# A change to a kernel

A Trainium2 kernel in Tile. Each change is traced through the code before it is run; then its result is given, and at the end why.

## The inputs

From the reference program:

~~~python
D_MODEL = 1024
BATCH = 1
SEQ = 256
DEPTH = 2
CTX_LEN = 256
GRID_W = 64
N_MIXERS = 3
E_BRANCH = 2 * D_MODEL
MLA_HEADS = D_MODEL // 64
MLA_NOPE = 128
MLA_ROPE = 64
MLA_V = 128
MLA_WIDTH = MLA_HEADS * MLA_V
MLA_Q_RANK = D_MODEL // 4
MLA_KV_RANK = D_MODEL // 8
MLA_SPLITS = (MLA_Q_RANK, MLA_Q_RANK + MLA_KV_RANK, MLA_Q_RANK + MLA_KV_RANK + MLA_ROPE)
MLA_IN = MLA_Q_RANK + MLA_KV_RANK + MLA_ROPE + MLA_WIDTH
ROPE_BASE = 10000.0
Q_BLOCK = 128
S5_GROUP = 16
S5_GROUPS = E_BRANCH // S5_GROUP
S5_STATE = 64
S5_CHUNK = 128
DT_MIN = 0.001
DT_MAX = 0.1
CONV_WIDTH = 31
CONV_PAD = CONV_WIDTH // 2
DEEPNORM_ALPHA = (2.0 * DEPTH) ** 0.25
DEEPNORM_BETA = (8.0 * DEPTH) ** -0.25
NORM_EPS = 1e-6
DEPTH_2 = 1
CHUNK = 64
LEFT_CHUNKS = 8
HEAD_DIM = 64
N_HEADS_A = 8
N_HEADS_B = 8
WIDTH_A = N_HEADS_A * HEAD_DIM
WIDTH_B = N_HEADS_B * HEAD_DIM
MAX_REL = 128
N_REL = 2 * MAX_REL + 1
QUERY_BLOCK = 128
D_FF = 2816
CONV_WIDTH_2 = 3
EPS = 1e-6
def setup_inputs(seed=0):
    out = dict(first_inputs(seed))
    for name, value in second_inputs(seed + 1).items():
        if name != "x":
            out[name + "_2"] = value
    return out
def setup_inputs(seed=0):
    import zlib
    import numpy as np
    out = dict(_drawn_inputs(seed))
    spreads = {}
    factors = {'ctx': 8.0,
     'c_ctx': 6.617,
     'b_mod': 8.0,
     'mla_w_in': 2.807,
     'mla_q_norm': 8.0,
     'mla_kv_norm': 8.0,
     'mla_w_uq': 6.922,
     'mla_w_uk': 7.618,
     'mla_w_uv': 2.925,
     'mla_w_out': 3.103,
     's5_w_in': 3.854,
     's5_lam_re': 64.0,
     's5_lam_im': 64.0,
     's5_log_dt': 64.0,
     's5_b_re': 64.0,
     's5_b_im': 64.0,
     's5_c_re': 64.0,
     's5_c_im': 64.0,
     's5_d': 4.21,
     's5_w_glu': 3.796,
     's5_b_glu': 8.0,
     's5_w_out': 3.754,
     'norm1_g_2': 5.758,
     'q_norm_g_2': 8.0,
     'k_norm_g_2': 8.0,
     'rel_bias_2': 3.764,
     'norm2_g_2': 3.782,
     'ffn_conv_b_2': 7.822}
    for name, (base, spread) in spreads.items():
        noise = np.random.default_rng([zlib.crc32(name.encode()), seed]).standard_normal(out[name].shape)
        drawn = base * np.exp(spread * noise) if base else spread * noise
        out[name] = __import__('jax').numpy.asarray(drawn.astype(out[name].dtype))
    for name, factor in factors.items():
        out[name] = (out[name] * factor).astype(out[name].dtype)
    return out
~~~

## The kernel

This version passes the check below. Parts that the changes do not touch are left out, as marked.

~~~python
import math
from contextlib import ExitStack
import numpy as np
import concourse.bass as bass
import concourse.bacc as bacc
import concourse.tile as tile
from concourse import mybir
from concourse.bass_utils import run_bass_kernel_spmd
F32 = mybir.dt.float32
F32R = mybir.dt.float32r
AF = mybir.ActivationFunctionType
ALU = mybir.AluOpType
AX = mybir.AxisListType
PSUM = bass.MemoryType.PSUM
DRAM = bass.MemoryType.DRAM
P = 128
D = 1024
KT = 8
NL = 256
NT = 512
HM = 16
ALPHA = 4.0 ** 0.25
EPS = 1e-6
MLA_SCALE = 192.0 ** -0.5
TWO_PI = 2.0 * math.pi
# ... lines 26 to 29 left out
ROUND = 1.5 * 2.0 ** 23
V_COND, V_BMOD, V_LN, V_NRM, V_QN, V_KVN = 0, 16, 64, 96, 112, 114
V_DSK, V_BGLU, V_QG, V_KG, V_CW, V_CB, V_END = 115, 147, 179, 180, 181, 313, 357
C_ID, C_BLK, C_TRI, C_CAU, C_COS, C_SIN, C_DG, C_END = 0, 128, 256, 384, 512, 768, 1024, 1040
PRE_LATE = 1
SUM_LAST = 2
WARM = (0, 0, 0, 0)
FR = 4
FRT = ("raw", "whi", "wlo", "raw")
FRK = (range(7), range(7, 8))
RAW_TILES = (8, 12, 9, 13, 10, 14, 11, 15)
RAW_TAGS = ("raw", "whi")
RUNS = (4,)
X2A = 4
FILLS = (3, 1, 2, 0, 1, 1, 0, 1, 1, 1, 1)
LNA = True
LNC = 2
NR = 2
TPM = (1, 2, 3, 4)
TOEP = 0
ZGM = 6
PREM = (1, 1, 1, 1, 1, 1, 0, 0)
HLL = False
NAT = (6, 8)
X1L = True
RK = ((0,0,None),(0,0,8),(1,0,None),(1,0,8))
TA = (4, 0, 5, 1, 6, 2, 7, 3)
RQ_AT = 10
ORD = ("p", "d", "s")
KS = (0, 0)
KVP = True
HALVES = ("T0", "K4", 0, "B", 1, "B", 2, "B", 3, "X", "B", "T1")
S5_LATE = 16
LATE_AT = ()
SL1 = 1
SL2 = 1
GREST = 3
KB = 2
FIRST_OUT = 2
GFIRST = 1
GPACE = 12
BOTH = False
UB = True
TZ = 2
S5_EARLY = 10
S5_SPLIT = range(2, 8)
GLU_PLAIN = 3
GLU_EARLY = 6
S5_UNITS = ((0,), (1,), (2,), (3,))
S5_PLAN = [("sums",0),("sums",1,(0,38)),("sums",2,(0,25),(1,25)),("sums",3,(1,25),(2,25)),("direct",0,4),("gates",0,5),("outputs",0,4),("scan",(1,13),(3,13)),("direct",4,8),("gates",5,13),("outputs",4,8),("direct",8,12),("scan",(2,38),(3,38)),("y",0,2),("gates",13,16),("outputs",8,12),("direct",12,16),("scan",(3,12)),("y",2,3),("glu",0,2),("outputs",12,16),("y",3,4),("glu",2,6)]
def _token_order():
    s, c = np.meshgrid(np.arange(4), np.arange(64), indexing="ij")
    return (4 * c + s).reshape(-1)
def _constants():
    tok = _token_order()
    pos_r, pos_c = tok // 64, tok % 64
    inv = np.float32(10000.0) ** (-np.arange(16, dtype=np.float32) / np.float32(16))
    ar = (pos_r[:, None].astype(np.float32) * inv).astype(np.float32)
    ac = (pos_c[:, None].astype(np.float32) * inv).astype(np.float32)
    ang = np.concatenate([ar, ar, ac, ac], axis=1)
    sign = np.concatenate([-np.ones(16), np.ones(16), -np.ones(16), np.ones(16)])
    cos = np.cos(ang.astype(np.float64)).T
    sin = (np.sin(ang.astype(np.float64)) * sign).T
    i = np.arange(P)
    c = np.zeros((P, C_END), np.float32)
    c[:, C_ID:C_ID + P] = np.eye(P)
    c[:, C_BLK:C_BLK + P] = (i[:, None] // 64 == i[None, :] // 64) / 64.0
    c[:, C_TRI:C_TRI + P] = i[:, None] >= i[None, :]
# ... lines 98 to 103 left out
def _feat(v):
    return np.asarray(v).reshape(-1, P).T
def _tiles(w, mb, ks=8):
    k, m = w.shape
    t = w.reshape(k // (P * ks), ks, P, m // mb, mb)
    return np.ascontiguousarray(t.transpose(3, 0, 2, 1, 4)).reshape(-1, P, ks * mb)
# ... lines 110 to 116 left out
    def mod_cols(l, j):
        return a["w_mod"][l][:, j * 512:(j + 1) * 512]
# ... lines 119 to 179 left out
class Builder:
    def __init__(self, tc, A, out, dbg=None):
        self.tc, self.nc, self.A, self.out = tc, tc.nc, A, out
        self.dbg = dbg or {}
        self.n = 0
    def t(self, pool, shape, dt=F32, tag=None, bufs=None):
        self.n += 1
        name = f"{tag or 'x'}_{self.n}"
        return pool.tile(list(shape), dt, name=name, tag=tag or name, bufs=bufs)
    def ps(self, tag="a", shape=(P, 512), dt=F32):
        return self.t(self.psp, shape, dt, tag, {"a": 4, "b": 2, "c": 2}[tag])
    def dump(self, name, ap):
        if name in self.dbg:
            self.nc.sync.dma_start(out=self.dbg[name], in_=ap)
    def mm(self, out, l, r, start, stop):
        self.last = self.ins(self.nc.tensor.matmul(out, l, r, start=start, stop=stop))
    @staticmethod
    def ins(x):
        return getattr(x, "ins", x)
    def mm3(self, out, l, r, start, stop):
        self.mm(out, l[0], r[0], start, False)
        self.mm(out, l[0], r[1], False, False)
        self.mm(out, l[1], r[0], False, stop)
    def split(self, hi, lo, src):
        self.nc.scalar.copy(hi, src)
        return self.tt(lo, src, hi.bitcast(F32), ALU.subtract)
    def stream(self, src, n):
        nc = self.nc
        raw = self.t(self.wp, [P, n], F32, "raw", 3)
        self.load = self.ins(nc.sync.dma_start(out=raw, in_=src))
        hi = self.t(self.wp, [P, n], F32R, "whi", 3)
        lo = self.t(self.wp, [P, n], F32R, "wlo", 3)
        self.split(hi, lo, raw)
        return hi, lo
    def unit(self, name, i, ks, mb):
        hi, lo = self.stream(self.A[name][i], ks * mb)
        v = lambda x: x.rearrange("p (k m) -> p k m", k=ks)
        return v(hi), v(lo)
    def linear(self, ps, name, i0, nu, ks, x, tok, start=True, stop=True, u0=0):
        for u in range(nu):
            hi, lo = self.unit(name, i0 + u, ks, P)
            for k in range(ks):
                kk = (u0 + u) * ks + k
                self.mm3(ps, (hi[:, k], lo[:, k]), (x[0][:, kk, tok], x[1][:, kk, tok]),
                         start and u == 0 and k == 0, stop and u == nu - 1 and k == ks - 1)
    def linear32(self, ps, name, i, x, tok):
        for _ in self.linears32([ps], name, [i], x, tok):
            pass
    def linears32(self, ps, name, ms, x, tok):
        raw = []
        for i in ms:
            raw.append(self.t(self.wp, [P, KT, P], F32, "raw", 3))
            self.nc.sync.dma_start(out=raw[-1].rearrange("p k m -> p (k m)"), in_=self.A[name][i])
        for k in range(KT):
            for w, p in zip(raw, ps):
                self.mm(p, w[:, k], x[:, k, tok], k == 0, k == KT - 1)
            yield
    def tt(self, out, a, b, op):
        return self.ins(self.nc.vector.tensor_tensor(out, a, b, op=op))
    def rstd(self, out, src, eps):
        if self.cols(out) > NL:
            self.nc.scalar.activation(out, src, AF.Ln, bias=eps)
            self.nc.scalar.activation(out, out, AF.Exp, scale=-0.5)
        else:
            self.nc.scalar.activation(out, src, AF.Sqrt, bias=eps)
            self.nc.vector.reciprocal(out, out)
    @staticmethod
    def cols(ap):
        return math.prod(ap.shape[1:])
    def early_table(self, pool, n, after):
        w = self.t(pool, [P, 1], F32, "warm", 1)
        self.nc.scalar.activation(w, after, AF.Ln if n > NL else AF.Sqrt, scale=0.0, bias=self.eps)
    def run(self):
        tc, nc = self.tc, self.nc
        with ExitStack() as es:
            self.cp = es.enter_context(tc.tile_pool(name="cst", bufs=1))
            self.wp = es.enter_context(tc.tile_pool(name="wts", bufs=3))
            self.big = es.enter_context(tc.tile_pool(name="big", bufs=1))
            self.psp = es.enter_context(tc.tile_pool(name="ps", bufs=1, space=PSUM))
            self.dp = es.enter_context(tc.tile_pool(name="dr", bufs=1, space=DRAM))
            self.consts()
            self.scratch()
            pool = lambda n, side=None: tc.tile_pool(name=n, bufs=1, side=side, reuse_waits="tile")
# ... lines 263 to 278 left out
    def s16(self, shape, dt=F32):
        return self.t(self.big, shape, dt, "s16", 5)
# ... lines 281 to 299 left out
    def scratch(self):
        d = lambda shape, n: self.t(self.dp, shape, F32, n)
        self.BTd = d([16, P, 1024], "BTd")
        self.CCd = d([16, P, 1024], "CCd")
        self.Kd = d([P, 16, 112], "Kd")
        self.Td = d([P, 64, 64], "Td")
        self.To = d([P, 64, 64], "To")
        self.FEd = d([P, 2304], "FEd")
        self.LAd = d([P, 24, P], "LAd")
        self.sgd = d([16, P, NL], "sgd")
        self.ud = d([P, 16, 4, P], "ud")
        self.yd = d([P, 16, 4, 64], "yd")
    def mod_steps(self, g):
        nc = self.nc
        ps = self.ps("a")
# ... lines 315 to 335 left out
        yield
    def mod_first(self, hf):
        nc = self.nc
        ps = self.ps("b")
# ... lines 340 to 351 left out
        for b in range(4):
            nc.tensor.transpose(pt[:, b].rearrange("p a b -> p (a b)"), rows[:, b * P:(b + 1) * P], self.ident)
        m = self.mod0.rearrange("p b (j h) r -> p b j h r", h=2)[:, :, :, hf]
        bias = self.vec[:, V_BMOD:V_BMOD + 16].rearrange("p (b j h) -> p b j h", b=4, h=2)[:, :, :, hf]
        self.tt(m, pt[:, :, 0:2, 0:2], bias.unsqueeze(3).to_broadcast([P, 4, 2, 2]), ALU.add)
        self.tt(m, m, pt[:, :, 2:4, 0:2], ALU.add)
        nc.vector.tensor_scalar(m[:, :, 1], m[:, :, 1], 1.0, None, op0=ALU.add)
        yield
    def region1(self, pool):
        self.mods = [self.t(self.cp, [P, 4, 4, 2]) for _ in range(3)]
        self.mod0, self.modg, self.mod1 = self.mods
        with pool("l0t") as self.l0t, pool("keep") as keep:
            with pool("pre0") as pre:
                FE, L4 = self.s5_factors(keep, pre)
                gates = self.mla_in()
                next(gates)
            with pool("pre1") as pre:
                bg = self.s5_pre(FE, self.pre_tiles(pre), 0, S5_EARLY)
                next(bg)
                next(bg)
                next(bg)
                with self.tc.issue_after(self.first_loads):
                    self.nc.sync.dma_start(out=self.FEd[:, :2048], in_=FE.rearrange("p f r g s -> p (f r g s)"))
                    self.nc.sync.dma_start(out=self.FEd[:, 2048:], in_=L4.rearrange("p r g -> p (r g)"))
                for m in range(HM - GREST):
                    next(gates)
                    if m * (S5_EARLY - 3) // GPACE != (m + 1) * (S5_EARLY - 3) // GPACE:
                        next(bg, None)
                for _ in bg:
                    pass
        return gates
    @staticmethod
    def sh(m, kt, r):
        return m[:, kt % 4, kt // 4, r:r + 1]
    @staticmethod
    def sc(m, kt, r):
        return m[:, kt % 4, 2 + kt // 4, r:r + 1]
    def gt(self, l, kt, r):
        return self.modg[:, kt % 4, 2 * l + kt // 4, r:r + 1]
    def rope(self, pool, out, x, tag, bufs=2):
        nc = self.nc
        cos = self.cst[:, C_COS:C_COS + NL]
        sin = self.cst[:, C_SIN:C_SIN + NL]
        r = self.t(pool, [P, NL], F32, tag, bufs)
        nc.vector.stream_shuffle(r, x, [j + 16 if j < 16 else j - 16 for j in range(32)])
        self.tt(r, r, sin, ALU.mult)
        self.tt(out, x, cos, ALU.mult)
        self.tt(out, out, r, ALU.add)
    def mla_in(self):
# ... lines 401 to 405 left out
        al = slice(0, NT)
        def ready(hf):
            kts = range(4 * hf, 4 * hf + 4)
            for kt in kts:
                for r in range(2):
                    sl = slice(r * NL, (r + 1) * NL)
                    nc.vector.tensor_scalar(xT[:, kt, sl], xT[:, kt, sl], self.sc(self.mod0, kt, r), self.sh(self.mod0, kt, r),
                                            op0=ALU.mult, op1=ALU.add)
            for kt in kts:
                self.h_last = self.split(hh[:, kt], hl[:, kt], xT[:, kt])
        def load(hf):
            for kt in range(4 * hf, 4 * hf + 4):
                nc.sync.dma_start(out=xT[:, kt], in_=self.A["xT"][:, kt])
        def half(ps, i, hf, plain=False):
            w = self.A["w_in1"][i][:, 512 * hf:512 * hf + 512]
            if plain:
                raw = self.t(self.wp, [P, 512], F32, "raw", 3)
# ... lines 423 to 425 left out
            for k in range(4):
                kk, c = 4 * hf + k, slice(k * P, (k + 1) * P)
                if plain:
                    self.mm(ps, raw[:, c], xT[:, kk], kk == 0, kk == KT - 1)
                else:
                    self.mm3(ps, (hi[:, c], lo[:, c]), (hh[:, kk], hl[:, kk]), kk == 0, kk == KT - 1)
        self.gates = [self.s16([P, 8, NT]) for _ in range(2)]
        first = [self.ps() for _ in range(4)]
        with self.in_order(*ORD):
            fm = [self.mod_first(hf) for hf in range(2)]
            self.keep_busy(self.ones[256], KS[0])
            for _ in range(4):
                next(fm[0])
                self.keep_busy(self.ones[256], KS[1])
            load(0)
            for op in HALVES:
                if op == "T0":
                    next(fm[0])
                    self.tables()
                    ready(0)
                elif op == "B":
                    next(fm[1])
                elif op[:1] == "K" if isinstance(op, str) else False:
                    self.keep_busy(self.ones[256], int(op[1:]))
                elif op == "X":
                    load(1)
                elif op == "T1":
                    next(fm[1])
                    ready(1)
                else:
                    half(first[op], op, 0, KVP and op == 0)
        mk = lambda shape: (self.t(l0, shape, F32R), self.t(l0, shape, F32R))
        self.ckv = mk([P, NT])
        self.V = mk([P, 4, P])
        self.qn = mk([P, 2, NT])
        self.kr = mk([P, NT])
        tmp = self.t(self.l0t, [P, NT], F32, "ltmp", 5)
        half(first[0], 0, 1, True)
        kv = self.t(self.l0t, [P, NT], F32, "ltmp", 5)
# ... lines 465 to 477 left out
        for j in range(2):
# ... lines 479 to 484 left out
            self.mm(pss, self.ones[256], sq, j == 0, j == 1)
            qs.append(q)
        rs = self.t(self.l0t, [P, NT], F32, "ltmp", 5)
        self.rstd(rs, pss, self.eps)
# ... lines 489 to 492 left out
        ps = first[3]
# ... lines 494 to 501 left out
        for m in range(HM):
            ps = self.ps()
            self.linear(ps, "w_in1", 4 + m, 1, KT, h, al)
            nc.scalar.activation(self.gates[m // 8][:, m % 8], ps, AF.Silu)
            yield
    def mla_heads(self, rest):
# ... lines 508 to 557 left out
            def rotary(ps, x, q, keys, stop):
                self.mm(ps, x[:, q], self.kr[0][:, keys], False, False)
                self.mm(ps, x[:, q], self.kr[1][:, keys], False, stop)
# ... lines 561 to 588 left out
        def values(h):
            pt_l, pt_c = st.pop(("pt", h))
            po = self.ps("a")
            for k in range(4):
                self.mm3(po[:, lat], (self.V[0][:, k], self.V[1][:, k]), (pt_l[0][:, k], pt_l[1][:, k]), k == 0, k == 3)
            for k in range(2):
                self.mm3(po[:, cx], (self.V[0][:, 2 + k], self.V[1][:, 2 + k]), (pt_c[0][:, k], pt_c[1][:, k]), k == 0, k == 1)
            o = pair([P, NT], "o", 2)
            self.split(o[0], o[1], po)
            st["o", h] = o
        def outputs(h):
            if h < 0:
                return
# ... lines 602 to 633 left out
    def softmax(self, pool, ps, n, scale, tag, bufs=2):
        nc = self.nc
        st = self.t(pool, [P, 4], F32, "st", 6)
        p = self.t(pool, [P, n], F32, tag, bufs)
        nc.vector.tensor_reduce(st[:, 0:1], ps, axis=AX.X, op=ALU.max)
        nc.vector.tensor_scalar(st[:, 1:2], st[:, 0:1], -scale, None, op0=ALU.mult)
        nc.scalar.activation(p, ps, AF.Exp, bias=st[:, 1:2], scale=scale, accum_out=st[:, 2:3])
        nc.vector.reciprocal(st[:, 3:4], st[:, 2:3])
        nc.vector.tensor_scalar(p, p, st[:, 3:4], None, op0=ALU.mult)
        return p
    def sums(self, pool, n, mean, tag="q", bufs=2, last=1):
        nc = self.nc
        pm = self.ps("b", (P, n)) if mean else None
# ... lines 647 to 649 left out
        def add(kt, z):
            sq = acc[0] if kt == 0 else self.t(pool, [P, n], F32, tag, bufs)
            nc.scalar.activation(sq, z, AF.Square)
            for i, (p, x) in list(enumerate(((pq, sq), (pm, z))[:1 + mean]))[::-1]:
                if 0 < kt < m:
                    self.tt(acc[i], first[0] if i and kt == 1 else acc[i], x, ALU.add)
                if kt >= m - 1:
                    self.mm(p, self.ones[1024], x if kt >= m else acc[i], kt == m - 1, kt == KT - 1)
            if kt == 0:
                first.append(z)
            if kt == KT - 2:
                self.early_table(pool, n, z[:, 0:1])
        first = []
        return add, pm, pq
    def keep_busy(self, x, n):
        if n:
            ps = self.ps("c", (P, x.shape[1]))
            for _ in range(n):
                self.mm(ps, self.ones[1024], x, True, True)
    def in_order(self, *engines):
        e = mybir.EngineType
        return self.tc.manual_schedule(engines={dict(v=e.DVE, s=e.Activation, g=e.Pool, p=e.PE, d=e.SP)[x] for x in engines})
# ... lines 672 to 702 left out
    def out_first(self):
        self.pp = [self.ps() for _ in range(2)]
        for i in range(2):
            self.linear(self.pp[i], "w_out1", 2 * i, 1, 8, self.acts[0], slice(0, NT), True, False)
    def mla_out(self, pool):
# ... lines 708 to 711 left out
        FE = self.t(tmp, [P, 2, 2, P, 4])
# ... lines 713 to 719 left out
        GB = self.t(tmp, [P, KT, 4])
# ... lines 721 to 725 left out
        def scaled(kt):
            nc.scalar.activation(zG[:, kt, :NL], z[:, kt, :NL], AF.Copy, scale=G[:, kt, 0:1])
            nc.vector.tensor_scalar(zG[:, kt, NL:], z[:, kt, NL:], G[:, kt, 1:2], None, op0=ALU.mult)
# ... lines 729 to 754 left out
        def each(kt):
            b, c = slice(0, NL), slice(NL, NT)
            nc.scalar.activation(z2[:, kt, c], z[:, kt, c], AF.Identity, scale=G[:, kt, 1:2], bias=Bt[:, kt, 1:2])
            self.h1_last = self.ins(nc.vector.tensor_scalar(
                z2[:, kt, b], z[:, kt, b], G[:, kt, 0:1], Bt[:, kt, 0:1], op0=ALU.mult, op1=ALU.add))
        z2 = self.s16([P, KT, NT])
# ... lines 761 to 765 left out
        def extra(i):
            for k in range(KT):
                self.mm(px[:, i], ws[i][:, k], GB[:, k], k == 0, k == KT - 1)
        with self.tc.issue_after(self.last):
            for i, k0, k1 in RK:
                if k1 is None:
# ... lines 772 to 791 left out
        rs, mu = self.layernorm(tmp, z, pm, pq, NT, each, normed)
        for i in range(len(NAT), NR):
            normed(rs, mu, i)
        room.close()
        for kt in range(KT):
            with self.tc.issue_after(self.h1_last) if X1L else ExitStack():
                nc.scalar.activation(self.x1[:, kt], z[:, kt, :NL], AF.Identity, scale=lng(0, kt), bias=lnb(0, kt))
        z = z2
        self.h1 = z
        self.dump("x1", self.x1)
    def s5_factors(self, keep, pre):
        nc = self.nc
        FE = self.t(keep, [P, 2, 2, P, 4])
        Fm, Em = FE[:, 0], FE[:, 1]
        lam = self.t(pre, [P, 3, P])
        nc.sync.dma_start(out=lam, in_=self.A["lam"])
        new = lambda: self.t(pre, [P, P], F32, "sp", 14)
        ts = lambda o, i, a, b, p, q: nc.vector.tensor_scalar(o, i, a, b, op0=p, op1=q)
        re, dt, x, th = new(), new(), new(), new()
# ... lines 811 to 820 left out
        ts(d, em, -1.0, 1.0, ALU.mult, ALU.add)
        nc.vector.reciprocal(d, d)
        nc.vector.scalar_tensor_tensor(em, em, 2.0, d, op0=ALU.mult, op1=ALU.mult)
        n = new()
        ts(n, th, 1.0 / TWO_PI, None, ALU.mult, ALU.bypass)
        ts(n, n, ROUND, None, ALU.add, ALU.bypass)
        ts(n, n, -ROUND, None, ALU.add, ALU.bypass)
        for cw in (CW1, CW2, CW3):
            nc.vector.scalar_tensor_tensor(th, n, -cw, th, op0=ALU.mult, op1=ALU.add)
        ts(th, th, -3.1415925, 3.1415925, ALU.max, ALU.min)
        s2, c2 = new(), new()
        half = self.t(pre, [P, 1])
        nc.gpsimd.memset(half, math.pi / 2)
        nc.scalar.activation(s2, th, AF.Sin, scale=0.5)
        nc.scalar.activation(c2, th, AF.Sin, scale=0.5, bias=half)
        sn, cm = new(), new()
        nc.vector.scalar_tensor_tensor(sn, s2, 2.0, c2, op0=ALU.mult, op1=ALU.mult)
        nc.vector.scalar_tensor_tensor(cm, s2, -2.0, s2, op0=ALU.mult, op1=ALU.mult)
        Lp = self.t(pre, [P, 2, 4, P])
        ts(s2, cm, 1.0, None, ALU.add, ALU.bypass)
        self.tt(Lp[:, 0, 0], ex, s2, ALU.mult)
        self.tt(Lp[:, 1, 0], ex, sn, ALU.mult)
        nr = new()
        self.tt(nr, em, s2, ALU.mult)
        self.tt(nr, nr, cm, ALU.add)
        ni = Lp[:, 1, 0]
        t1, t2 = new(), new()
        self.cmul(pre, Lp[:, :, 1:2], Lp[:, :, 0], Lp[:, :, 0:1])
        self.cmul(pre, Lp[:, :, 2:4], Lp[:, :, 1], Lp[:, :, 0:2])
        Q = self.t(pre, [P, 2, 4, P])
        self.tt(t1, re, re, ALU.mult)
        self.tt(t2, im, im, ALU.mult)
        self.tt(d, t1, t2, ALU.add)
        nc.vector.reciprocal(d, d)
        self.tt(t1, nr, re, ALU.mult)
        self.tt(t2, ni, im, ALU.mult)
        self.tt(t1, t1, t2, ALU.add)
        self.tt(Q[:, 0, 0], t1, d, ALU.mult)
        self.tt(t1, ni, re, ALU.mult)
        self.tt(t2, nr, im, ALU.mult)
        self.tt(t1, t1, t2, ALU.subtract)
        self.tt(Q[:, 1, 0], t1, d, ALU.mult)
        self.cmul(pre, Q[:, :, 1:4], Q[:, :, 0], Lp[:, :, 0:3])
        f, b = slice(0, 64), slice(64, 128)
        gs = lambda x: x.rearrange("p s g -> p g s")
        def tables():
            for ri in range(2):
                nc.scalar.copy(Em[f, ri], gs(Lp[f, ri]))
                nc.scalar.copy(Em[b, ri], gs(Lp[b, ri, ::-1]))
            for ri in range(2):
                nc.gpsimd.tensor_copy(Fm[f, ri], gs(Q[f, ri, ::-1]))
                nc.gpsimd.tensor_copy(Fm[b, ri], gs(Q[b, ri]))
            nc.scalar.copy(L4, Lp[:, :, 3])
        L4 = self.t(keep, [P, 2, P])
        self.tables = tables
        return FE, L4
    def cmul(self, pool, o, a, b):
        k, n = b.shape[2], b.shape[3]
        t = [self.t(pool, [P, 2, 3, n], F32, "cm", 2)[:, :, :k] for _ in range(2)]
        for j in range(2):
            x = a[:, j].unsqueeze(1).unsqueeze(1).to_broadcast([P, 2, k, n])
            self.tt(t[j], x, b[:, ::-1] if j else b, ALU.mult)
        self.tt(o[:, 0], t[0][:, 0], t[1][:, 0], ALU.subtract)
        self.tt(o[:, 1], t[0][:, 1], t[1][:, 1], ALU.add)
    def s5_steps(self, pool):
        nc = self.nc
        cur = self.t(pool, [P, 2, P])
        nc.gpsimd.dma_start(out=cur.rearrange("p r g -> p (r g)"), in_=self.FEd[:, 2048:])
        for l in range(6):
            LA = self.t(pool, [P, 4, P], F32, "LA", 2)
            nc.scalar.copy(LA[:, 0:2], cur)
# ... lines 892 to 898 left out
    def pre_tiles(self, pool):
        bufs = dict(bc=2, bt=3, Bp=2, BT=2, sk=2)
        return lambda tag, shape: self.t(pool, shape, F32, tag, bufs.get(tag, 1))
    def late_tiles(self, A, B):
        off, at = dict(FE=(A, 0, 1), Bp=(A, 2048, 1), bt=(A, 3072, 2), zc=(B, 0, 1), Ks=(B, 1792, 1), zb=(B, 2240, 1),
                       bc=(B, 2752, 2), sk=(B, 3776, 2)), {}
        def new(tag, shape):
            if tag in ("BT", "CC"):
                return self.t(self.wp, shape, F32, {"BT": "whi", "CC": "wlo"}[tag], 3)
            T, o, bufs = off[tag]
            n = math.prod(shape[1:])
            i = at[tag] = (at.get(tag, -1) + 1) % bufs
            v = T[:, o + i * n:o + i * n + n]
            names = "abcde"[:len(shape) - 1]
            return v.rearrange("p (%s) -> p %s" % (" ".join(names), " ".join(names)),
                               **{c: d for c, d in zip(names, shape[1:])})
        return new
    def s5_pre(self, FE, new, sb0, sb1):
        nc = self.nc
        Fm, Em = FE[:, 0], FE[:, 1]
        f, b = slice(0, 64), slice(64, 128)
        zb = new("zb", [P, 2, 8, 32])
        zc = new("zc", [P, 8, 2, 112])
        for z in (zb, zc):
            nc.gpsimd.memset(z, 0.0)
        for sb in range(sb0, sb1):
            bc = new("bc", [P, 4, 8, 16])
            nc.gpsimd.dma_start(out=bc.rearrange("p a b c -> p a (b c)"), in_=self.A["bc"][sb])
            g = slice(8 * sb, 8 * sb + 8)
            fac = lambda T, ri: T[:, ri, g].unsqueeze(2).to_broadcast([P, 8, 16, 4])
            val = lambda j: bc[:, j].unsqueeze(3).to_broadcast([P, 8, 16, 4])
            tmp = lambda: new("bt", [P, 8, 64])
            Bt = new("Bp", [P, 2, 8, 64])
            Bp = Bt.rearrange("p r g (i s) -> p r g s i", s=4)
            CC = new("CC", [P, 8, 2, 64])
            at = lambda x: x.rearrange("p g (o t) -> p g o t", t=4)
            for j, T, o in ((0, Fm, lambda ri: Bt[:, ri]), (2, Em, lambda ri: CC[:, :, ri])):
                with self.tc.issue_after(self.h_last) if sb >= PRE_LATE else ExitStack():
                    m1, m2 = tmp(), tmp()
                    self.tt(at(m1), fac(T, 0), val(j), ALU.mult)
# ... lines 939 to 945 left out
                    else:
                        nc.vector.scalar_tensor_tensor(o(1), m1, -1.0, m2, op0=ALU.mult, op1=ALU.subtract)
            with self.tc.issue_after(self.first_loads) if sb < 2 else ExitStack():
                (nc.sync if sb < 2 else nc.gpsimd).dma_start(
                    out=self.CCd[sb], in_=CC.rearrange("p g r c -> p (g r c)"))
            BT = new("BT", [P, 4, 2, P])
            for q in range(2):
                pt = self.ps("c", (P, 2, 2, P))
                for e in range(2):
                    pr = 2 * q + e
                    for ri in range(2):
                        src = Bt[:, ri, 2 * pr:2 * pr + 2].rearrange("p g x -> p (g x)")
                        nc.tensor.transpose(pt[:, e, ri], src, self.ident)
                nc.scalar.copy(BT[:, 2 * q:2 * q + 2], pt)
            nc.scalar.dma_start(out=self.BTd[sb], in_=BT.rearrange("p a b c -> p (a b c)"))
# ... lines 961 to 989 left out
    def s5_toeplitz(self, sb0, sb1, part=range(8)):
        Kv = self.Kd.rearrange("(q j) i c -> j i q c", j=2)
        q = slice(4 * sb0, 4 * sb1)
        for j in range(2):
            for s in range(4):
                if 4 * j + s not in part:
                    continue
                r = 64 * j + s
                self.nc.gpsimd.dma_start(out=self.Td[r:r + 61:4, q], in_=Kv[j, :, q, 16 * (3 - s):16 * (3 - s) + 64])
    def s5(self):
# ... lines 1000 to 1032 left out
        def place(m, ps):
            u = self.t(l1, [P, 4, 2, 64], F32, "Ub", 2) if UB else self.t(self.wp, [P, 4, 2, 64], F32, "wlo", 3)
            nc.scalar.copy(u, ps.rearrange("p (r s c) -> p s r c", r=2, s=4))
            nc.scalar.dma_start(out=self.ud[8 * m:8 * m + 8].rearrange("g i s c -> (g i) (s c)"),
                                in_=u.rearrange("p s r c -> p (s r c)"))
            take_back(m)
        def take_back(m):
            U[m] = self.t(l1, [P, 4, 2, 64], F32, "U", 4)
            self.u_read = self.ins(nc.gpsimd.dma_start(out=U[m].rearrange("p q r c -> p q (r c)"),
                                                       in_=udr[:, 4 * m:4 * m + 4]))
        def chunk_sums(m):
            un, od = unit[m // 4], m % 2
            w = 32 * len(S5_UNITS[un])
            m0 = 4 * S5_UNITS[un][0]
            if m == m0:
                Sl[un] = [(late.pop(0) if late else self.s16([P, 4096])).rearrange("p (n r w) -> p n r w", r=2, w=w)
                          for _ in S5_UNITS[un]]
            if not od:
                Sc["x"] = self.t(l1, [P, 64, 2, 16], F32, "Sc", 2)
            S = Sc["x"]
            BT = self.t(self.wp, [P, 4, 2, P], F32, "whi", 3)
            nc.sync.dma_start(out=BT.rearrange("p a b c -> p (a b c)"), in_=self.BTd[m])
            ev = lambda x: x.rearrange("p q r c -> p c r q")
            for q in range(0, 4, 2):
                pS = [self.ps("a", (P, 2, 2, 2, 64)) for _ in range(2)]
                for e in range(2):
                    for ri in range(2):
                        for d, s in ((f, 1), (b, -1)):
                            for j in range(2):
                                rw = slice(64 * j, 64 * j + 64)
                                self.mm(pS[j][d, e, ri], BT[rw, q + e, ri, d], U[m][rw, q + e, :, ::s], True, True)
                for j in range(2):
                    g0 = 2 * q + j
# ... lines 1066 to 1074 left out
            LA = self.t(l1, [P, 24, 16], F32, "LA", 2)
            nc.gpsimd.dma_start(out=LA, in_=self.LAd[:, :, 8 * m - 8:8 * m + 8])
            for l in range(6):
                w, n = 1 << l, 32 >> l
                yield from self.scan_tree(S[:, w - 1::2 * w], S[:, 2 * w - 1::2 * w], LA[:, 4 * l:4 * l + 4], n)
            nc.vector.tensor_copy(Sl[un][0][:, 0, :, 8 * (m - m0) - 8:8 * (m - m0) + 8], S[:, 63])
        def scan(un):
            prev = Sl[un][0][:, 0]
            g0, w = 32 * S5_UNITS[un][0], 32 * len(S5_UNITS[un])
            n = 2048 // w
            for k in range(1, 64):
                cur = Sl[un][k // n][:, k % n]
                yield from self.scan_step(prev, cur, LA0[:, :, g0:g0 + w], w)
                prev = cur
        def direct(m):
# ... lines 1090 to 1094 left out
            T = Tz[m % TZ]
# ... lines 1096 to 1098 left out
            for q in range(4):
                self.mm(py[:, q], T[:, q], Ul[:, q], m % 2 == 0 and q == 0, False)
            pys[m] = pys["x"]
        def outputs(m):
            un = unit[m // 4]
            S, m0 = Sl[un], 4 * S5_UNITS[un][0]
            CC = self.t(self.wp, [P, 8, 2, 64], F32, "wlo", 3)
            nc.sync.dma_start(out=CC.rearrange("p a b c -> p (a b c)"), in_=self.CCd[m])
            if m % 2 == 0:
                pys["b"] = self.ps("a", (P, 2, 4, 64))
            py, pb = pys.pop(m), pys["b"]
            for q in range(4):
                for ri in range(2):
                    for j in range(2):
                        g = 2 * q + j
                        for x, D in enumerate(S):
                            n = D.shape[1]
                            o = slice(64 * j, 64 * j + 64), m % 2, q
                            end = m % 2 == 1 and q == 3 and ri == 1
                            v = D[:, :, ri, 8 * (m - m0) + g]
                            self.mm(py[o][:, n * x:n * x + n], CC[f, g, ri], v[f], False, end)
                            self.mm(pb[o][:, 64 - n * x - n:64 - n * x], CC[b, g, ri], v[b, ::-1],
                                    m % 2 == 0 and q == 0 and ri == 0 and x == 0, end)
            done[m] = self.last
            if m % 2:
                Y = self.t(l1, [P, 8, 64], F32, "Yb", 2)
                nc.scalar.copy(Y, pb.rearrange("p m q c -> p (m q) c"))
                self.tt(Y, py.rearrange("p m q c -> p (m q) c"), Y, ALU.add)
                nc.scalar.dma_start(out=ydw[:, 4 * m - 4:4 * m + 4], in_=Y)
        def gate(m):
            ps = self.ps("b", (P, NL))
            self.linear32(ps, "w_u", 16 + m, self.h1, lat)
            sg = self.t(l1, [P, NL], F32, "sg", 2)
            nc.scalar.activation(sg, ps, AF.Silu)
            nc.scalar.dma_start(out=self.sgd[m], in_=sg)
        def activate(b):
            if b == 0:
                self.y = self.s16([P, 16, NL], F32R), self.s16([P, 16, NL], F32R)
            y = y32[:, 4 * b:4 * b + 4]
            nc.gpsimd.dma_start(out=y, in_=self.yd[32 * b:32 * b + 32].rearrange("(i g) o t c -> (g o) i (t c)", i=4))
            nc.scalar.activation(y, y, AF.Gelu_apprx_tanh)
            with self.tc.issue_after(self.step_last):
                for i in range(4):
                    self.split(self.y[0][:, 4 * b + i], self.y[1][:, 4 * b + i], y[:, i])
        def glu(m, k0=0, k1=KT, after=None):
            if k0 == 0:
                self.pp.append(self.ps("a" if m < 4 else "b", (P, 2, NL)))
            pp = self.pp[m]
            if m < GLU_PLAIN:
                if k0 == 0:
                    self.raws = [self.t(self.wp, [P, KT, P], F32, "raw", 3) for _ in range(2)]
                    for e in range(2):
                        nc.sync.dma_start(out=self.raws[e].rearrange("p k m -> p (k m)"), in_=self.A["w_glu"][4 * m + 2 * e])
                with self.tc.issue_after(done[after]) if after is not None else ExitStack():
                    for k in range(k0, k1):
                        for e in range(2):
                            self.mm(pp[:, e], self.raws[e][:, k], y32[:, k], k == 0 and e == 0, False)
            else:
                for e in range(2):
                    self.linear(pp[:, e], "w_glu", 4 * m + 2 * e, 1, 8, self.y, lat, e == 0, False)
        def sums(m0, m1):
            for m in range(m0, m1):
                if NR <= m + 2 < 16:
                    inputs(m + 2)
                for sb, at in LATE_AT:
                    if at == m:
                        if sb < 16:
                            next(bg)
                        else:
                            self.s5_toeplitz(TOEP, 16)
                if S5_LATE == 16 and m in TPM:
                    with self.tc.issue_after(self.u_read):
                        i = TPM.index(m)
                        n = 8 // len(TPM)
                        self.s5_toeplitz(0, 16, range(n * i, n * i + n))
                yield from chunk_sums(m)
# ... lines 1175 to 1177 left out
        def kernel(m):
            q = slice(4 * m, 4 * m + 4)
            a = self.t(l1, [P, 4, 64], F32, "Ul", 3)
            o = self.t(l1, [P, 4, 64], F32, "Ysb", 2)
            with self.tc.issue_after(self.u_read):
                nc.gpsimd.dma_start(out=a, in_=self.Td[:, q])
            nc.scalar.copy(o.rearrange("p q (o t) -> p q t o", t=4), a.rearrange("p q (t o) -> p q t o", t=4))
            nc.scalar.dma_start(out=self.To[:, q], in_=o)
        def take(it, n=1):
            for _ in range(n):
                next(it, None)
        def turns(parts):
            for k in range(3 * max([n for _, n in parts], default=0)):
                for blk, n in parts:
                    if k < 3 * n:
                        take(s[blk])
                        yield
        unit = {b: un for un, bs in enumerate(S5_UNITS) for b in bs}
        s = [scan(un) for un in range(len(S5_UNITS))]
        late = [self.s16([P, 4096]) for _ in range(3)]
        bg = iter(())
        if S5_LATE < 16:
            new = self.late_tiles(*late[1:])
            FE = new("FE", [P, 2, 2, P, 4])
            nc.gpsimd.dma_start(out=FE.rearrange("p f r g s -> p (f r g s)"), in_=self.FEd[:, :2048])
            bg = self.s5_pre(FE, new, S5_LATE, 16)
        for m in range(NR):
            take_back(m)
        for m in range(NR, 2):
            inputs(m)
        self.pp = []
        y32 = None
        with ExitStack() as es:
            for what, *x in S5_PLAN:
                if what == "order":
                    es.enter_context(self.in_order("p"))
                elif what in ("direct", "outputs", "gates", "y", "glu"):
                    if what == "y" and y32 is None:
                        y32 = self.t(l1, [P, 16, NL], F32, "hl", 1)
                    if len(x) > 2:
                        glu(x[0], *x[2:])
                        continue
                    for m in range(*x):
                        dict(direct=direct, outputs=outputs, gates=gate, y=activate, glu=glu)[what](m)
                else:
                    steps = x[what == "sums":]
                    n, ops = turns(steps), 3 * sum(k for _, k in steps)
                    if what == "sums":
                        for i, _ in enumerate(sums(4 * x[0], 4 * x[0] + 4)):
                            take(n, ops * (i + 1) // 48 - ops * i // 48)
                    take(n, 999)
    def scan_tree(self, a, d, lam, n):
        t = self.t(self.l1, [P, 32, 2, 2, 16], F32, "sc", 1)[:, :n]
        for x in range(2):
            self.tt(t[:, :, x], lam[:, 2 * x:2 * x + 2].unsqueeze(1).to_broadcast([P, n, 2, 16]),
                    a[:, :, x].unsqueeze(2).to_broadcast([P, n, 2, 16]), ALU.mult)
            yield
        for i in range(2):
            self.tt(d, d, t[:, :, i], ALU.add)
            yield
    def scan_step(self, a, d, lam, w):
        t = self.t(self.l1, [P, 2, 2, w], F32, f"ss{w}", 2)
        self.tt(t, lam.rearrange("p (x r) g -> p x r g", x=2), a.unsqueeze(2).to_broadcast([P, 2, 2, w]), ALU.mult)
        yield
        for i in range(2):
            self.step_last = self.tt(d, d, t[:, i], ALU.add)
            yield
    def s5_glu(self):
# ... lines 1246 to 1269 left out
        self.raw = self.s16([P, KT, NL + 2])
        G = self.raw[:, :, NL:]
# ... lines 1272 to 1287 left out
    def norms(self, z, add, pm, pq):
# ... lines 1289 to 1294 left out
        def run(n):
            for _ in range(n):
                while products and next(products[0], self) is self:
                    products.pop(0)
        def keep(k):
            o = stage[k // 2][:, k % 2]
            nc.scalar.copy(o, self.raws[k])
            self.raws[k] = o
# ... lines 1303 to 1306 left out
        S, M, R = self.stat
# ... lines 1308 to 1361 left out
    def raw_product(self, j, tag):
        ps = self.ps("a", (P, NL + 2))
        raw = self.t(self.wp, [P, KT, P], F32, tag, 3)
        self.nc.sync.dma_start(out=raw.rearrange("p k m -> p (k m)"), in_=self.A["w_qk"][j])
        self.raws.append(ps)
        for k in range(KT):
            self.mm(ps, raw[:, k], self.raw[:, k], k == 0, k == KT - 1)
            yield
# ... lines 1370 to 1388 left out
    def block2_attn(self):
# ... lines 1390 to 1410 left out
        V = lambda tt, ab, m: (vh[:, tt, ab, 128 * m:128 * m + 128], vl[:, tt, ab, 128 * m:128 * m + 128])
# ... lines 1412 to 1426 left out
        def stick_scores(h):
            rw, m = rows(h), h // 2
            ps = self.ps("b", (P, 384))
            self.mm3(ps[:, 0:256], two(qk, 12 + m, rw, s0), two(qk, 8 + m, rw, lat), True, False)
            self.mm(ps[:, 0:128], tri[:, 2], neg, False, True)
            self.mm3(ps[:, c1], two(qk, 12 + m, rw, s1), two(qk, 8 + m, rw, s1), True, False)
            self.mm(ps[:, c1], tri[:, 2], neg, False, True)
            nc.scalar.copy(zb[:, h], ps)
            nc.scalar.activation(sp[:, h], zb[:, h], AF.Abs)
            self.exp_last = self.ins(nc.scalar.activation(sp[:, h], sp[:, h], AF.Exp, scale=-1.0))
# ... lines 1437 to 1465 left out
        def norms():
            self.rstd(rqk, rqk, self.eps)
            for m in range(4):
                nc.vector.scalar_tensor_tensor(ka[:, m], ka[:, m], gn, rk[:, m], op0=ALU.mult, op1=ALU.mult)
                self.split(qh[:, 4 + m], ql[:, 4 + m], ka[:, m])
        def gate(m):
            ps = self.ps("a", (P, NL))
            self.linear(ps, "w_gate", m, 1, KT, hn, lat)
            nc.scalar.activation(gp[m // 8][:, m % 8], ps, AF.Tanh, scale=0.5)
        def mix(ab, h, w):
            rw, m = rows(h), h // 2
            po = self.ps("a", (P, NL))
            self.mm3(po, V(0, ab, m), (w[0][:, 0:256], w[1][:, 0:256]), True, False)
            self.mm3(po[:, s1], V(1, ab, m), (w[0][:, c1], w[1][:, c1]), False, True)
            self.split(oh[rw, ab, m], ol[rw, ab, m], po[rw])
# ... lines 1481 to 1531 left out
        def heads(fn, fill):
            hs = [fn(h) for h in range(8)]
            for i in range(10):
                for h in (i, i - 1, i - 2):
                    if 0 <= h < 8:
                        next(hs[h])
                fill(i)
# ... lines 1539 to 1557 left out
        def more(n):
            for f in fill[:n]:
                f()
            del fill[:n]
# ... lines 1562 to 1565 left out
        for m in range(4):
            gate(m)
        def gates(i):
            for m in range(4 + 12 * i // 10, 4 + 12 * (i + 1) // 10):
                gate(m)
# ... lines 1571 to 1573 left out
        for mm in range(4):
            W = [self.unit("w_br", 2 * mm + ab, 4, 256) for ab in range(2)]
# ... lines 1576 to 1639 left out
def _build(arrays, dbg=()):
    nc = bacc.Bacc("TRN2", target_bir_lowering=False, num_devices=1)
    A = {k: nc.dram_tensor(f"in_{k}", v.shape, F32, kind="ExternalInput").ap() for k, v in arrays.items()}
    out = nc.dram_tensor("out_x", (D, NL), F32, kind="ExternalOutput").ap()
    dv = {k: nc.dram_tensor(f"dbg_{k}", s, F32, kind="ExternalOutput").ap() for k, s in dict(dbg).items()}
    with tile.TileContext(nc, schedule_with_timeline_sim=True) as tc:
        Builder(tc, A, out, dv).run()
    return nc
def kernel(**inputs):
    arrays = _layout({k: v for k, v in inputs.items() if not k.startswith("cv_")})
    nc = _build(arrays)
    r = run_bass_kernel_spmd(nc, [{f"in_{k}": v for k, v in arrays.items()}], core_ids=[0])
    got = r.results[0]["out_x"]
    return np.ascontiguousarray(got.T).reshape(1, NL, D)
~~~

## The check

Each version is built for the chip and then run in the instruction-level simulator with its race detector on. The run must end, and the outputs must be finite and agree with the reference within bounds. A version can fail by a data race, a semaphore race, a deadlock, NaN or inf, wrong values, a read of memory that it has not written, or a refusal by the build. The simulator fills memory that was never written with NaN and refuses most reads of bytes that still belong to an earlier tile. Tile gives a tile its slot at its first write; tiles of one tag take their slots in the order in which the code first writes them, while other ready work may be reordered; a deadlock over slots is found when the kernel is built.

## Change 1, to the kernel above

~~~diff
--- before.py
+++ after.py
@@ -58,7 +58,7 @@
 ORD = ("p", "d", "s")
 KS = (0, 0)
 KVP = True
-HALVES = ("T0", "K4", 0, "B", 1, "B", 2, "B", 3, "X", "B", "T1")
+HALVES = ("T0", "K4", 0, "B", 1, "F", "B", 2, "B", 3, "X", "B", "T1")
 S5_LATE = 16
 LATE_AT = ()
 SL1 = 1
@@ -74,9 +74,10 @@
 S5_EARLY = 10
 S5_SPLIT = range(2, 8)
 GLU_PLAIN = 3
+GLU_B = (2, 3)
 GLU_EARLY = 6
-S5_UNITS = ((0,), (1,), (2,), (3,))
-S5_PLAN = [("sums",0),("sums",1,(0,38)),("sums",2,(0,25),(1,25)),("sums",3,(1,25),(2,25)),("direct",0,4),("gates",0,5),("outputs",0,4),("scan",(1,13),(3,13)),("direct",4,8),("gates",5,13),("outputs",4,8),("direct",8,12),("scan",(2,38),(3,38)),("y",0,2),("gates",13,16),("outputs",8,12),("direct",12,16),("scan",(3,12)),("y",2,3),("glu",0,2),("outputs",12,16),("y",3,4),("glu",2,6)]
+S5_UNITS = ((0, 1), (2, 3))
+S5_PLAN = [("sums",0),("sums",1),("sums",2,(0,30)),("gates",0,5),("sums",3,(0,33)),("direct",0,4),("gates",5,10),("outputs",0,4),("scan",(1,20)),("direct",4,8),("gates",10,14),("outputs",4,8),("scan",(1,20)),("direct",8,12),("gates",14,16),("y",0,2),("scan",(1,23)),("direct",12,16),("glu",0,2),("outputs",8,12),("y",2,3),("glu",2,4),("outputs",12,16),("y",3,4),("glu",4,6)]
 def _token_order():
     s, c = np.meshgrid(np.arange(4), np.arange(64), indexing="ij")
     return (4 * c + s).reshape(-1)
@@ -441,8 +442,10 @@
             for op in HALVES:
                 if op == "T0":
                     next(fm[0])
-                    self.tables()
+                    self.tables(0)
                     ready(0)
+                elif op == "F":
+                    self.tables(1)
                 elif op == "B":
                     next(fm[1])
                 elif op[:1] == "K" if isinstance(op, str) else False:
@@ -836,7 +839,7 @@
         sn, cm = new(), new()
         nc.vector.scalar_tensor_tensor(sn, s2, 2.0, c2, op0=ALU.mult, op1=ALU.mult)
         nc.vector.scalar_tensor_tensor(cm, s2, -2.0, s2, op0=ALU.mult, op1=ALU.mult)
-        Lp = self.t(pre, [P, 2, 4, P])
+        Lp = self.t(pre, [P, 2, P, 4]).rearrange("p r g s -> p r s g")
         ts(s2, cm, 1.0, None, ALU.add, ALU.bypass)
         self.tt(Lp[:, 0, 0], ex, s2, ALU.mult)
         self.tt(Lp[:, 1, 0], ex, sn, ALU.mult)
@@ -847,7 +850,7 @@
         t1, t2 = new(), new()
         self.cmul(pre, Lp[:, :, 1:2], Lp[:, :, 0], Lp[:, :, 0:1])
         self.cmul(pre, Lp[:, :, 2:4], Lp[:, :, 1], Lp[:, :, 0:2])
-        Q = self.t(pre, [P, 2, 4, P])
+        Q = self.t(pre, [P, 2, P, 4]).rearrange("p r g s -> p r s g")
         self.tt(t1, re, re, ALU.mult)
         self.tt(t2, im, im, ALU.mult)
         self.tt(d, t1, t2, ALU.add)
@@ -863,14 +866,16 @@
         self.cmul(pre, Q[:, :, 1:4], Q[:, :, 0], Lp[:, :, 0:3])
         f, b = slice(0, 64), slice(64, 128)
         gs = lambda x: x.rearrange("p s g -> p g s")
-        def tables():
+        def tables(hf):
             for ri in range(2):
-                nc.scalar.copy(Em[f, ri], gs(Lp[f, ri]))
-                nc.scalar.copy(Em[b, ri], gs(Lp[b, ri, ::-1]))
-            for ri in range(2):
-                nc.gpsimd.tensor_copy(Fm[f, ri], gs(Q[f, ri, ::-1]))
-                nc.gpsimd.tensor_copy(Fm[b, ri], gs(Q[b, ri]))
-            nc.scalar.copy(L4, Lp[:, :, 3])
+                if hf:
+                    nc.scalar.copy(Fm[f, ri], gs(Q[f, ri, ::-1]))
+                    nc.scalar.copy(Fm[b, ri], gs(Q[b, ri]))
+                else:
+                    nc.scalar.copy(Em[f, ri], gs(Lp[f, ri]))
+                    nc.scalar.copy(Em[b, ri], gs(Lp[b, ri, ::-1]))
+            if hf:
+                nc.scalar.copy(L4, Lp[:, :, 3])
         L4 = self.t(keep, [P, 2, P])
         self.tables = tables
         return FE, L4
@@ -1114,7 +1119,7 @@
                         for x, D in enumerate(S):
                             n = D.shape[1]
                             o = slice(64 * j, 64 * j + 64), m % 2, q
-                            end = m % 2 == 1 and q == 3 and ri == 1
+                            end = m % 2 == 1 and q == 3 and ri == 1 and x == len(S) - 1
                             v = D[:, :, ri, 8 * (m - m0) + g]
                             self.mm(py[o][:, n * x:n * x + n], CC[f, g, ri], v[f], False, end)
                             self.mm(pb[o][:, 64 - n * x - n:64 - n * x], CC[b, g, ri], v[b, ::-1],
@@ -1129,20 +1134,21 @@
             ps = self.ps("b", (P, NL))
             self.linear32(ps, "w_u", 16 + m, self.h1, lat)
             sg = self.t(l1, [P, NL], F32, "sg", 2)
-            nc.scalar.activation(sg, ps, AF.Silu)
+            self.gate_last = self.ins(nc.scalar.activation(sg, ps, AF.Silu))
             nc.scalar.dma_start(out=self.sgd[m], in_=sg)
         def activate(b):
             if b == 0:
                 self.y = self.s16([P, 16, NL], F32R), self.s16([P, 16, NL], F32R)
             y = y32[:, 4 * b:4 * b + 4]
             nc.gpsimd.dma_start(out=y, in_=self.yd[32 * b:32 * b + 32].rearrange("(i g) o t c -> (g o) i (t c)", i=4))
-            nc.scalar.activation(y, y, AF.Gelu_apprx_tanh)
+            with self.tc.issue_after(self.gate_last):
+                nc.scalar.activation(y, y, AF.Gelu_apprx_tanh)
             with self.tc.issue_after(self.step_last):
                 for i in range(4):
                     self.split(self.y[0][:, 4 * b + i], self.y[1][:, 4 * b + i], y[:, i])
         def glu(m, k0=0, k1=KT, after=None):
             if k0 == 0:
-                self.pp.append(self.ps("a" if m < 4 else "b", (P, 2, NL)))
+                self.pp.append(self.ps("b" if m in GLU_B else "a", (P, 2, NL)))
             pp = self.pp[m]
             if m < GLU_PLAIN:
                 if k0 == 0:
~~~

### Trace

1. Hunks in order.
- `HALVES` gains `"F"` after the second half and before its `"B"`.
- `GLU_B = (2, 3)` is new. `S5_UNITS` becomes two units of two blocks, and `S5_PLAN` is rewritten.
- `mla_in` calls `tables(0)` at `"T0"` and `tables(1)` at `"F"`.
- `Lp` and `Q` are stored [P,2,128,4] and viewed as p r s g.
- `tables(hf)` makes Em in half 0, Fm and L4 in half 1. The GpSimd copies become ScalarE copies.
- `outputs` sets `end` only on the last tile x.
- `gate` records `gate_last`, and the Gelu is issued after it.
- `glu` takes PSUM tag b for m = 2, 3 and a otherwise.

2. Does the dispatch accept `"F"`? `elif op == "F"` stands before the `"K"` test and the `else`, so `half` is never called with a string. `"B"` still occurs four times and `"T1"` once, so `fm[1]` is advanced as often as before.

3. Who writes FE and L4 before the first read? `s5_factors` defines `self.tables`, and then `next(gates)` runs `mla_in` to its first yield, which lies past the whole HALVES loop. `s5_pre` and the DMAs to `FEd` come after that. Half 0 writes Em for f and b and both ri; half 1 writes Fm for the same four, plus L4. All of FE is covered. The copies run SBUF to SBUF with starts at partitions 0 and 64, all from dim 0, which ScalarE may do.

4. Can the fixed order of PE, SP and Activation block on `tables(1)`? It waits for Q, which DVE computes from `nr`, `re`, `im` and Lp. Their ScalarE inputs (`AF.Sin` and others) are issued in `s5_factors`, ahead of it. DVE is not in `ORD`. Nothing printed makes Q depend on a later ScalarE instruction, so there is no cycle.

5. Layout. The view of [P,2,128,4] has shape [P,2,4,128]. `Lp[:, 0, 0]` is 128 elements at step 4. `cmul` reads `b.shape[2]`, `b.shape[3]` = 1,128, then 2,128, then 3,128 for Q, as before. `gs(Lp[f, ri])` gives g at step 4 and s at step 1; `::-1` on s gives step -1. These rearranges merge no axes and values are unchanged. The size stays 4 KiB per partition each.

6. Unit geometry. `w = 64`, `"p (n r w)"` of 4096 gives n = 32, and there are two tiles per unit. m = 0 pops two `late` tiles. m = 8 pops the third and makes one `s16`. That is four tiles in all, the same as four units of one. With `h1` live this fills the five s16 slots. The closing copy in `chunk_sums` writes columns `8 * (m - m0) - 8 :`, and at m-m0 = 7 that is 48:56 up to 64, inside w. How the other rows are placed lies in left-out lines of `chunk_sums`; the list over `S5_UNITS[un]` shows it already holds several tiles.

7. Scan trips. `n = 2048 // 64 = 32`. k = 1 uses Sl[0] row 1; k = 32 uses Sl[1] row 0 with prev Sl[0] row 31; k = 63 uses Sl[1] row 31. `LA0[:, :, g0:g0 + w]` is 0:64 and 64:128. The plan gives unit 0 30+33 = 63 steps and unit 1 20+20+23 = 63. Each step is three yields, so 189 takes finish the generator's work. `take(n, 999)` exceeds 99, so no turn is lost. Scan 0 starts in `("sums",2,…)`, after blocks 0 and 1. Scan 1 starts after sums 3. Outputs 0–7 follow scan 0's end, and outputs 8–15 follow the final 23. Scratch `ss64` adds 1 KiB in total over one `ss32` pair.

8. Output indices. For x = 0, 1: py columns 0:32, 32:64; pb columns 32:64, 0:32, each with `v[b, ::-1]`. Step k lands at position 63-k: k = 0 at 63, k = 31 at 32, k = 32 at 31, k = 63 at 0. The operand column `8 * (m - m0) + g` peaks at 63.

9. Flags in pb. The start is at m even, q = 0, ri = 0, x = 0, once per j. j = 0 covers partitions 0–63 and j = 1 covers 64–127, so different quadrants. The Trainium skill's PSUM page says a first matmul clears the written bits of its bank over the quadrants it writes; x = 1's columns are then clear and get overwritten first, and ri = 1 accumulates. No second start falls in the same quadrants. The last x now carries `end`, after which no write follows.

10. Readiness of y. `("y",0,2)` reads yd 0:64, from outputs 0–7, which stand earlier. `self.y` needs two s16 slots: unit 0's two tiles are freed by outputs 7. All 16 gates precede `y`, so `gate_last` exists and is gate 15's instruction, on the same engine as the Gelu. `step_last` at the first y is a step of scan 1 already traced.

11. `("direct",12,16)` now precedes `("outputs",8,12)`. Which tag holds py? Those lines of `direct` are left out. In the passing plan pp0, pp1, py12, py14 and pb12 would overfill tag a, so py is in b or c, each with two slots. py12 then waits for outputs 9, which is later code but may be scheduled earlier, since no `"order"` entry is in the plan. If py is in c: outputs 8 needs pb8 (a), behind pp0 and pp1 (a); those need the Gelu, behind gate 15 (b), which nothing in c holds. No cycle.

12. If py were in b: py8 and py10 hold both slots, gate 14 waits for outputs 9, pb8 waits behind pp0's first write, pp0 waits for the Gelu, and the new edge makes that wait for gate 15. That would be a deadlock. The printed lines do not fix the tag. Within printed `s5`, tag c has no user while gates sit between each `direct` and its `outputs` on b, which makes c the natural home of py. The risk stays open but small.

13. `pys["x"]` is overwritten by direct 12, yet `pys[m] = pys["x"]` stores each per m and `pys.pop(m)` finds py8. `pys["b"]` is set by outputs only.

14. PSUM held at the end. Tag a: pp0, pp1, then pb8 to pb14 in turn through two slots, then pp4, pp5: four. Tag b: pp2, pp3 after all gates: two. `glu(3)` holds two wlo slots at most; CC of outputs 12–15 can rotate through the third. Before, b was held by pp4 and pp5, which finish later if taken in order; the lines of `s5_glu` are left out.

15. Glu data. glu 0 and 1 read `y32[:, 0:8]`, written by y 0 and y 1. glu 3 onward reads `self.y` k 0–7, also from y 0 and 1. `GLU_PLAIN` is unchanged.

16. Weighing. The indices, step totals, flags and table coverage all close. The riskiest new access is py12 ahead of outputs 8 together with the Gelu edge. `pys[m] = pys["x"]` closes the naming, and the absence of `"order"` leaves outputs 8 free to go first. A deadlock would need py in tag b. The forecast is a pass, with deadlock as the main alternative.

Verdict before the run: it passes the check (chance of passing: 75 in 100).

### Result

The version passed the check.

## Why change 1 passed

A near version deadlocked:

~~~text
DeadlockException: Deadlock detected!
Tile raw_1611_9079 (needed by I-9080, InstDMACopy from kernel.py::209) is waiting for a slot of tag 'raw' of pool 'wts' (bufs=3); all of that tag's slots are held by raw_1601_8988, raw_1604_9018, raw_1608_9049.
Tile a_1593_8705 (needed by I-8707, InstMatmult from kernel.py::195) is waiting for a slot of tag 'a' of pool 'ps' (bufs=4); all of that tag's slots are held by a_1568_8295, a_1571_8316, a_1582_8621, a_1585_8642.
Tile wlo_1598_8907 (needed by I-8908, InstDMACopy from kernel.py::1110) is waiting for a slot of tag 'wlo' of pool 'wts' (bufs=3); all of that tag's slots are held by wlo_1592_8703, wlo_1594_8770, wlo_1596_8840.
[cut]
~~~

From that version to this one:

~~~diff
--- before.py
+++ after.py
@@ -75,4 +75,5 @@
 S5_SPLIT = range(2, 8)
 GLU_PLAIN = 3
+GLU_B = (2, 3)
 GLU_EARLY = 6
 S5_UNITS = ((0, 1), (2, 3))
@@ -1119,5 +1120,5 @@
                             n = D.shape[1]
                             o = slice(64 * j, 64 * j + 64), m % 2, q
-                            end = m % 2 == 1 and q == 3 and ri == 1
+                            end = m % 2 == 1 and q == 3 and ri == 1 and x == len(S) - 1
                             v = D[:, :, ri, 8 * (m - m0) + g]
                             self.mm(py[o][:, n * x:n * x + n], CC[f, g, ri], v[f], False, end)
@@ -1148,5 +1149,5 @@
         def glu(m, k0=0, k1=KT, after=None):
             if k0 == 0:
-                self.pp.append(self.ps("a" if m < 4 else "b", (P, 2, NL)))
+                self.pp.append(self.ps("b" if m in GLU_B else "a", (P, 2, NL)))
             pp = self.pp[m]
             if m < GLU_PLAIN:
~~~

The risky place is PSUM tag a, which has four slots. The new `S5_PLAN` puts `("glu",2,4)` before `("outputs",12,16)`; the old plan ran glu 2 to 5 after it. A `pp` tile stays held, because the product in `glu` takes only the first 8 of 16 k tiles, and the rest needs y from outputs 8 to 15.

The line that keeps it right is `self.ps("b" if m in GLU_B else "a", (P, 2, NL))`. Tag a holds pp0 and pp1, pb12 and pb14 use the other two slots, and pp4 and pp5 take those afterwards. pp2 and pp3 sit in b once the gates are done.

The near version had `"a" if m < 4 else "b"`. Counting the tile numbers back from `wlo_1598` as CC of outputs 15 makes `a_1568`, `a_1571`, `a_1582` and `a_1585` pp0 to pp3, and `a_1593` pb12. That identification is by count but fits every printed id. The `wlo` and `raw` waits follow: CC12 to CC14 fill `wlo` and glu 4 and 5 fill `raw`, all behind pb12. The rule, that a tile waits for a slot of its tag, comes from the message. The changed `end` flag allocates nothing and is not part of this fault. The old plan protected the old tag line in the passing kernel.

On a chip. No chip run of this version is shown, and a pass in the simulator leaves that open.

The trace in hindsight. Step 14 decided it: it counts four tiles in a and two in b. It never says that pp2 and pp3 in a, with pp0 and pp1, would have left pb12 no slot, and step 16 ranks py12 as the riskiest access instead.

Step 12 is false in "gates sit between each `direct` and its `outputs`": none stands between `("direct",12,16)` and `("outputs",12,16)`. The choice of tag c for py there was a guess from left-out lines of `direct`. The near message rules out tag a for py12 and py14, since the four holders are pp tiles; step 12's own chain rules out b, because with py8 and py10 in b the plan would deadlock before pp0 is written, yet pp0 is a holder in the near message and this version passed. That leaves c, the tag the trace guessed. Step 6 on row placement and step 14 on `s5_glu` also rested on left-out lines.

To carry over. When a plan is reordered so that half-finished PSUM accumulators start before the work that feeds their second half, count the held tiles of each tag at that point and check that the feeding work still gets a slot.
